# A change to a kernel

A Trainium2 kernel in Tile. Each change is traced through the code before it is run; then its result is given, and at the end why.

## The inputs

From the reference program:

~~~python
D_MODEL = 1024
BATCH = 1
SEQ = 2048
DEPTH = 1
CHUNK = 64
MIX_WIDTH = D_MODEL
HG_WIDTH = MIX_WIDTH // 2
HG_HEAD_DIM = 128
HG_HEADS = HG_WIDTH // HG_HEAD_DIM
S5_WIDTH = MIX_WIDTH - HG_WIDTH
S5_GROUP = 16
S5_GROUPS = S5_WIDTH // S5_GROUP
S5_STATE = 64
IN_WIDTH = 4 * HG_WIDTH + S5_WIDTH
D_FF = ((8 * D_MODEL // 3) + 127) // 128 * 128
CONV_WIDTH = 3
EPS = 1e-6
DT_MIN = 1e-3
DT_MAX = 1e-1
kernel_name = "hgrn2_s5_parallel_hybrid_block"
_drawn_inputs = setup_inputs
def setup_inputs(seed: int = 0) -> dict:
    key = jax.random.key(seed)
    ks = jax.random.split(key, 24)
    f32 = jnp.float32
    def nrm(k, shape, s):
        return jax.random.normal(k, shape, f32) * s
    def gain(k, shape):
        return 1.0 + 0.02 * jax.random.normal(k, shape, f32)
    a_im = jnp.broadcast_to(jnp.pi * jnp.arange(S5_STATE, dtype=f32), (DEPTH, S5_GROUPS, S5_STATE))
    return {
        "x": nrm(ks[0], (BATCH, SEQ, D_MODEL), 1.0),
        "in_norm_g": gain(ks[1], (DEPTH, D_MODEL)),
        "w_in": nrm(ks[2], (DEPTH, D_MODEL, IN_WIDTH), D_MODEL ** -0.5),
        "hg_lb": nrm(ks[3], (DEPTH + 1, HG_WIDTH), 0.1),
        "hg_norm_g": gain(ks[4], (DEPTH, HG_WIDTH)),
        "s5_a_re": -0.5 * jnp.exp(nrm(ks[5], (DEPTH, S5_GROUPS, S5_STATE), 0.02)),
        "s5_a_im": jnp.array(a_im),
        "s5_log_dt": jax.random.uniform(ks[6], (DEPTH, S5_GROUPS), f32, math.log(DT_MIN), math.log(DT_MAX)),
        "s5_b_re": nrm(ks[7], (DEPTH, S5_GROUPS, S5_STATE, S5_GROUP), (2 * S5_GROUP) ** -0.5),
        "s5_b_im": nrm(ks[8], (DEPTH, S5_GROUPS, S5_STATE, S5_GROUP), (2 * S5_GROUP) ** -0.5),
        "s5_c_re": nrm(ks[9], (DEPTH, S5_GROUPS, S5_GROUP, S5_STATE), S5_STATE ** -0.5),
        "s5_c_im": nrm(ks[10], (DEPTH, S5_GROUPS, S5_GROUP, S5_STATE), S5_STATE ** -0.5),
        "s5_d": nrm(ks[11], (DEPTH, S5_WIDTH), 1.0),
        "s5_w_glu": nrm(ks[12], (DEPTH, S5_WIDTH, S5_WIDTH), S5_WIDTH ** -0.5),
        "s5_b_glu": nrm(ks[13], (DEPTH, S5_WIDTH), 0.01),
        "w_out": nrm(ks[14], (DEPTH, MIX_WIDTH, D_MODEL), MIX_WIDTH ** -0.5),
        "ffn_norm_g": gain(ks[15], (DEPTH, D_MODEL)),
        "w_up": nrm(ks[16], (DEPTH, D_MODEL, 2 * D_FF), D_MODEL ** -0.5),
        "conv_w": nrm(ks[17], (DEPTH, CONV_WIDTH, 2 * D_FF), CONV_WIDTH ** -0.5),
        "conv_b": nrm(ks[18], (DEPTH, 2 * D_FF), 0.01),
        "w_down": nrm(ks[19], (DEPTH, D_FF, D_MODEL), D_FF ** -0.5),
        "final_norm_g": gain(ks[20], (D_MODEL,)),
    }
def setup_inputs(seed=0):
    import zlib
    import numpy as np
    out = dict(_drawn_inputs(seed))
    spreads = {}
    factors = {'in_norm_g': 2.828,
     'hg_norm_g': 6.844,
     's5_a_re': 8.0,
     's5_b_re': 3.457,
     's5_b_im': 3.448,
     's5_c_re': 3.442,
     's5_c_im': 3.46,
     's5_b_glu': 8.0,
     'ffn_norm_g': 4.178,
     'conv_b': 8.0,
     'final_norm_g': 2.953}
    for name, (base, spread) in spreads.items():
        noise = np.random.default_rng([zlib.crc32(name.encode()), seed]).standard_normal(out[name].shape)
        drawn = base * np.exp(spread * noise) if base else spread * noise
        out[name] = __import__('jax').numpy.asarray(drawn.astype(out[name].dtype))
    for name, factor in factors.items():
        out[name] = (out[name] * factor).astype(out[name].dtype)
    return out
~~~

## The kernel

This version passes the check below. Parts that the changes do not touch are left out, as marked.

~~~python
import math
from collections import defaultdict
from contextlib import ExitStack
import numpy as np
import concourse.bass as bass
from concourse import mybir
F32 = mybir.dt.float32
F32R = mybir.dt.float32r
I32 = mybir.dt.int32
AF = mybir.ActivationFunctionType
ALU = mybir.AluOpType
PSUM = bass.MemoryType.PSUM
DRAM = bass.MemoryType.DRAM
P = 128
SEQ = 2048
D = 1024
KT = D // P
HALF = 1024
BLK = 512
HEADS = 4
GROUPS = 32
PAIRS = 16
TS = 8
NCH = HALF // TS
NF = 22
# ... lines 26 to 37 left out
def _body(ctx, tc, A, out, dbg=None):
    nc = tc.nc
    VE, SC, GP, PE = nc.vector, nc.scalar, nc.gpsimd, nc.tensor
    dma = nc.sync.dma_start
    def tt(eng, o, a, b, op):
        eng.tensor_tensor(o, a, b, op=op)
    def mul(o, a, b, eng=VE):
        eng.tensor_tensor(o, a, b, op=ALU.mult)
    def add(o, a, b, eng=VE):
        eng.tensor_tensor(o, a, b, op=ALU.add)
    def sub(o, a, b, eng=VE):
        eng.tensor_tensor(o, a, b, op=ALU.subtract)
# ... lines 50 to 54 left out
    def stt(o, a, s, b, op0, op1, eng=VE):
        eng.scalar_tensor_tensor(o, a, s, b, op0=op0, op1=op1)
    dp = ctx.enter_context(tc.tile_pool(name="dram", bufs=1, space=DRAM))
# ... lines 58 to 60 left out
    h_d = dp.tile([SEQ, D], F32, name="h_d")
    gv_d = dp.tile([NF, P, SEQ], F32, name="gv_d")
# ... lines 63 to 65 left out
    sm = ctx.enter_context(tc.tile_pool(name="sm", bufs=2))
    xp = ctx.enter_context(tc.tile_pool(name="xp", bufs=4, side="right"))
# ... lines 68 to 71 left out
    def x_tile(dt=F32):
        return xp.tile([P, D], dt, tag="x", name="xt")
    def rsqrt_mean(ss, n, width, tag, out=None, pool=None):
        pool = pool or sm
        v = pool.tile([P, n], F32, tag=tag + "v", name="rs_v")
        ts(v, ss, 1.0 / width, ALU.mult, EPS, ALU.add)
        yi = pool.tile([P, n], I32, tag=tag + "i", name="rs_i")
        ts(yi, v.bitcast(I32), 1, ALU.logical_shift_right)
        y = out if out is not None else pool.tile([P, n], F32, tag=tag + "y", name="rs_y")
        ts(y.bitcast(I32), yi, -1.0, ALU.mult, float(0x5F3759DF), ALU.add)
        t = pool.tile([P, n], F32, tag=tag + "t", name="rs_t")
        for _ in range(3):
            stt(t, y, -0.5, y, ALU.mult, ALU.mult)
            mul(t, t, v)
            stt(y, t, 1.5, y, ALU.add, ALU.mult)
        return y
    def halves(t):
        return [t[:, 0:BLK], t[:, BLK:D]]
    def block_flips(xs, gcol, dst, pool, tag):
        def one(kt):
            ps = pool.tile([P, BLK], F32, tag=tag, name="ps_x")
            for i in range(4):
                PE.transpose(ps[:, i * P : (i + 1) * P], xs[i][kt // 4][:, (kt % 4) * P : (kt % 4 + 1) * P], ident)
            g = par[:, gcol + kt : gcol + kt + 1]
            h = dst[0][kt // 4][kt % 4]
            SC.activation(h, ps, AF.Copy, scale=g)
            stt(dst[1][kt // 4][kt % 4], ps, g, h.bitcast(F32), ALU.mult, ALU.subtract)
        return [(lambda kt=kt: one(kt)) for kt in range(KT)]
    def split(raw, h, l, eng=GP):
        SC.activation(h, raw, AF.Copy)
        sub(l, raw, h.bitcast(F32), eng)
# ... lines 103 to 112 left out
    with ExitStack() as p1:
# ... lines 114 to 116 left out
        wp = p1l.enter_context(tc.tile_pool(name="wp", bufs=2))
        sp = p1.enter_context(tc.tile_pool(name="sp", bufs=1, side="right"))
        hp = p1.enter_context(tc.tile_pool(name="hp", bufs=1, side="right"))
        ps_tr = p1.enter_context(tc.tile_pool(name="ps_tr", bufs=2, space=PSUM))
        ps_od = p1.enter_context(tc.tile_pool(name="ps_od", bufs=2, space=PSUM))
        def x_load(blk, tags=None):
            xs = []
            for j in range(4):
# ... lines 125 to 129 left out
                else:
                    for i in range(2):
                        xs.append(hp.tile([P, BLK], F32, tag=tags[j], name="xt_" + tags[j], bufs=2))
                        dma(xs[-1], src[:, i * BLK : (i + 1) * BLK])
            return xs
        def x_square(xs):
            acc = hp.tile([P, BLK], F32, tag="ks", name="xacc")
# ... lines 137 to 142 left out
        def x_rstd(acc):
            ps = ps_tr.tile([P, 4], F32, tag="tr", name="ps_ss")
            for i in range(4):
                PE.matmul(ps[:, i : i + 1], acc[:, i * P : (i + 1) * P], ones, start=True, stop=True)
            return rsqrt_mean(ps, 4, D, "x")
        def x_spread(r, tb):
# ... lines 149 to 152 left out
            SC.activation(rx[tb], ps.rearrange("p i t -> p (i t)"), AF.Copy)
        def x_split(xs, xn, k):
            g = par[:, C_ING + k : C_ING + k + 1]
            h = xn[0][k // 4][:, k % 4]
            SC.activation(h, xs[k], AF.Copy, scale=g)
            stt(xn[1][k // 4][:, k % 4], xs[k], g, h.bitcast(F32), ALU.mult, ALU.subtract)
        def load_w(cb, n=1, between=(), engs=(GP,)):
            raw = wp.tile([P, KT * P], F32, tag="wraw", name="wraw")
            wh = wp.tile([P, KT * P], F32R, tag="wh", name="wh")
            wl = wp.tile([P, KT * P], F32R, tag="wl", name="wl")
            for i in range(n):
                q = slice(i * D // n, (i + 1) * D // n)
                dma(raw[:, q], A["win"][cb].rearrange("p k c -> p (k c)")[:, q])
                split(raw[:, q], wh[:, q], wl[:, q], engs[i % len(engs)])
# ... lines 167 to 180 left out
        def dve_exp(o, x, n, tag):
# ... lines 182 to 187 left out
            stt(xc, k, -0.693359375, xc, ALU.mult, ALU.add)
            stt(xc, k, 2.12194440e-4, xc, ALU.mult, ALU.add)
            p = cs.tile([P, n], F32, tag=tag + "c", name="ex_c", bufs=1)
            ts(p, xc, EXP_C[7], ALU.mult)
            for i in range(6, 0, -1):
                stt(p, p, EXP_C[i], xc, ALU.add, ALU.mult)
            ki = cs.tile([P, n], I32, tag=tag + "d", name="ex_d", bufs=1)
            ts(ki, k, 127.0, ALU.add, 8388608.0, ALU.mult)
            stt(o, p, 1.0, ki.bitcast(F32), ALU.add, ALU.mult)
        def dve_sincos(co, si, ph, n, tag):
# ... lines 198 to 207 left out
            stt(r, k, -c1, ph, ALU.mult, ALU.add)
            stt(r, k, -c2, r, ALU.mult, ALU.add)
            stt(r, k, -c3, r, ALU.mult, ALU.add)
            mul(r2, r, r)
            ts(s, r2, 1.0 / 362880, ALU.mult)
            stt(s, s, -1.0 / 5040, r2, ALU.add, ALU.mult)
            stt(s, s, 1.0 / 120, r2, ALU.add, ALU.mult)
            stt(s, s, -1.0 / 6, r2, ALU.add, ALU.mult)
# ... lines 216 to 218 left out
            stt(c, c, 1.0 / 40320, r2, ALU.add, ALU.mult)
            stt(c, c, -1.0 / 720, r2, ALU.add, ALU.mult)
            stt(c, c, 1.0 / 24, r2, ALU.add, ALU.mult)
            stt(c, c, -0.5, r2, ALU.add, ALU.mult)
# ... lines 223 to 225 left out
            odd, sg = t("odd"), t("sg")
            ts(kb, ki, 1, ALU.bitwise_and)
            ts(odd, kb, 1.0, ALU.mult)
# ... lines 229 to 231 left out
            ts(ev, odd, -1.0, ALU.mult, 1.0, ALU.add)
            mul(a, s, ev)
            mul(b, c, odd)
# ... lines 235 to 237 left out
            mul(b, s, odd)
            sub(a, a, b)
            mul(co, a, sg)
        def cmul(o_re, o_im, ar, ai, br, bi, tmp, eng=VE, neg_im=False):
            mul(o_re, ar, br, eng)
            mul(tmp, ai, bi, eng)
            sub(o_re, o_re, tmp, eng)
            mul(o_im, ar, bi, eng)
            mul(tmp, ai, br, eng)
            if neg_im:
                stt(o_im, o_im, -1.0, tmp, ALU.mult, ALU.subtract, eng)
            else:
                add(o_im, o_im, tmp, eng)
# ... lines 251 to 285 left out
        def s5_params():
# ... lines 287 to 339 left out
            for _ in range(3):
# ... lines 341 to 343 left out
                stt(b[1], a[0], 2.0, a[1], ALU.mult, ALU.mult)
# ... lines 345 to 369 left out
        class S5:
            def __init__(self, hf, bt):
                self.hf, self.bt, self.p0 = hf, bt, 2 * bt
                self.pq = slice(2 * bt, 2 * bt + 2)
                self.cq = slice(hf * NCH, (hf + 1) * NCH)
            def prepare(self):
# ... lines 376 to 378 left out
                if self.hf:
# ... lines 380 to 391 left out
            def load_u(self):
                self.ug = sp.tile([P, 4, NCH], F32, tag="kr" if self.hf and self.bt % 2 else "ug", name="ug")
                c0 = 64 * self.bt
                dma(self.ug, u_d[c0 : c0 + 64, :, self.cq].rearrange("(g p) s c -> (p s) g c", g=4))
            def input_map(self):
                if self.hf:
# ... lines 398 to 403 left out
                SC.activation(self.tw, ps, AF.Copy)
# ... lines 405 to 441 left out
            def local_maps(self):
                pq, bt, p0 = self.pq, self.bt, self.p0
                self.tv = sp.tile([P, 2, 2, P], F32, tag="tv", name="tv", bufs=2)
                if self.hf:
# ... lines 446 to 458 left out
            def kernel_rows(self):
                pq, bt, p0 = self.pq, self.bt, self.p0
                self.mt = sp.tile([P, 2, 2, P], F32, tag="mt", name="mt")
                if self.hf:
                    dma(self.mt.rearrange("p g j c -> p (g j c)"), tb_d[bt, 3])
                else:
# ... lines 465 to 475 left out
                    SC.activation(kr[:, :, 128:256], kp, AF.Copy)
# ... lines 477 to 483 left out
                    for g2 in range(2):
                        dma(mr[:, g2].rearrange("p j s q -> p j (s q)"),
                            bass.AP(m.tensor, m.offset + 128 + g2 * 128 * (MS - 16), [[MS - 16, P], [256, 2], [1, P]]))
                        SC.activation(self.mt[:, g2].rearrange("p j (q s) -> p j s q", q=16), mr[:, g2], AF.Copy)
                    dma(tb_d[bt, 3], self.mt.rearrange("p g j c -> p (g j c)"))
            def output_map(self):
# ... lines 490 to 495 left out
                SC.activation(ys, y, AF.Copy)
# ... lines 497 to 502 left out
        class Unit:
            def __init__(self, h, hf, tb):
                self.h, self.tb = h, tb
                self.t0 = hf * HALF + tb * BLK
                self.first = hf == 0 and tb == 0
            def gate(self, ps_f):
# ... lines 509 to 513 left out
                SC.activation(kf, ff, AF.Sigmoid, scale=-1.0)
                SC.activation(ff, kf, AF.Identity, scale=lbn[:, h : h + 1], bias=ones)
                SC.activation(kf, kf, AF.Copy, scale=lb1[:, h : h + 1])
# ... lines 517 to 523 left out
            def keys(self):
# ... lines 525 to 531 left out
                for i in range(4):
                    SC.activation(kt[:, i, 1], kt[:, i, 0], AF.Copy, scale=self.e1[:, i])
                self.e12 = sm.tile([P, 4, 1], F32, tag="e12", name="e12")
                mul(self.e12, self.e1, self.e2)
            def query(self, ps_q):
# ... lines 537 to 539 left out
                for i in range(4):
                    SC.activation(qb[:, i, 1], qb[:, i, 2], AF.Copy, scale=self.e1[:, i])
            def scores(self):
# ... lines 543 to 554 left out
                for i in range(4):
                    SC.activation(self.ks[:, i], kt[:, i, 1:3].rearrange("p b t -> p (b t)"), AF.Copy, scale=self.e2[:, i])
            def value(self, ps_v):
                self.vt = hp.tile([P, BLK], F32, tag="vt", name="vt")
                SC.activation(self.vt, ps_v, AF.Copy)
            def flip(self, src, tag, bufs, scale=None):
# ... lines 561 to 564 left out
                if scale is None:
                    SC.activation(dst, ps, AF.Copy)
                else:
                    for i in range(4):
                        SC.activation(dst[:, i], ps[:, i], AF.Copy, scale=scale[:, i : i + 1])
# ... lines 570 to 574 left out
            def gatez(self, ps_g):
                self.gs = gs = hp.tile([P, BLK], F32, tag="gs", name="gs", bufs=2)
                z = hp.tile([P, BLK], F32, tag="on", name="z")
                mul(z, ps_g, rx[self.tb])
                SC.activation(gs, z, AF.Sigmoid)
                mul(gs, z, gs)
            def states(self):
# ... lines 582 to 587 left out
                if not self.first:
                    VE.tensor_copy(c0, c)
                for i in range(4):
                    dst = c if i == 3 else st[:, i]
                    src = c0 if i == 0 else st[:, i - 1]
                    if self.first and i == 0:
                        VE.tensor_copy(dst, pd[:, i])
                    else:
                        stt(dst, src, self.e12[:, i], pd[:, i], ALU.mult, ALU.add)
            def outputs(self):
                po = ps_od.tile([P, 4, P], F32, tag="od", name="ps_o")
                am = attms[self.tb]
                for i in range(4):
                    fresh = self.first and i == 0
# ... lines 602 to 605 left out
                ss = sm.tile([P, 4], F32, tag="oss", name="oss")
                junk = hp.tile([P, 4, P], F32, tag="vt", name="junk")
                for i in range(4):
                    SC.activation(junk[:, i], po[:, i], AF.Square, accum_out=ss[:, i : i + 1])
                r = rsqrt_mean(ss, 4, P, "o")
                self.on = on = hp.tile([P, 4, P], F32, tag="on", name="on")
                mul(on, po, r.unsqueeze(2).to_broadcast([P, 4, P]))
            def store(self):
# ... lines 614 to 618 left out
                stt(og, pt, par[:, C_HGG + h : C_HGG + h + 1], self.gs, ALU.mult, ALU.mult)
                dma(og_d[h * P : (h + 1) * P, self.t0 : self.t0 + BLK], og)
        GA = 2.0 * math.sqrt(2.0 / math.pi)
        def y_gelu(b):
            ys = []
            for j in range(2):
                y = x_tile()
# ... lines 626 to 629 left out
                w = x_tile()
                SC.activation(w, y, AF.Square)
                ts(w, w, GA * 0.044715, ALU.mult, GA, ALU.add)
                mul(w, w, y)
                SC.activation(w, w, AF.Sigmoid)
                mul(y, y, w)
                ys.append(y)
            return ys
        todo = defaultdict(list)
        def at(slot, fn, *args):
            todo[slot].append((fn, args))
        for hf in range(2):
            for h in range(HEADS):
                s0 = 40 * hf + 8 + 8 * h
                for tb in range(2):
                    u = Unit(h, hf, tb)
                    todo["unit", hf, h, tb] = u
# ... lines 647 to 653 left out
            for bt in range(8):
                s0 = 40 * hf + 10 + (27 * bt + 6) // 8
                b = S5(hf, bt)
# ... lines 657 to 670 left out
        def x_first(j):
            xt = x_tile()
# ... lines 673 to 679 left out
        acc = x_square(x0)
# ... lines 681 to 686 left out
        for hf in range(2):
            for n in range(40):
                slot = 40 * hf + n
# ... lines 690 to 698 left out
                if slot == 0:
                    x_spread(x_rstd(acc), 0)
                if n == 1:
                    if hf == 0:
                        x1 = x_load(1, ("k", "eb", "vn", "gs"))
# ... lines 704 to 706 left out
                    acc = x_square(x1)
                if n == 2:
                    r1 = x_rstd(acc)
# ... lines 710 to 719 left out
                if cb < 4:
# ... lines 721 to 725 left out
                    c0 = hf * NCH + tb * 64
                    dma(u_d[cb * P : (cb + 1) * P, :, c0 : c0 + 64], t)
                else:
                    h, kind = (cb - 4) // 4, (cb - 4) % 4
                    u = todo["unit", hf, h, tb]
                    (u.gate, u.query, u.value, u.gatez)[kind](ps)
                for fn, args in todo.pop(slot, ()):
# ... lines 733 to 735 left out
                if slot == 33:
                    acc = x_square(x0)
                if slot == 34:
                    r1 = x_rstd(acc)
                if slot == 73:
                    y0 = y_gelu(0)
                if slot == 77:
                    graw = []
                    for cb in range(4):
                        if cb % 2 == 0:
                            raw = x_tile()
                        graw.append(halves(raw)[cb % 2])
                        dma(graw[cb], A["wglu"][cb].rearrange("p k c -> p (k c)"))
                    oraw = {}
                    for kt in range(2):
                        raw = sp.tile([P, D], F32, tag="wt", name="oraw", bufs=2)
                        dma(raw, A["wout"][kt])
                        oraw[kt] = halves(raw)
                    for kt, tags in enumerate((("tw", "te"), ("zi", "z2"), ("z", "kr"), ("ug", "mt"), ("tv", "tv"), ("k", "k")), 2):
# ... lines 755 to 761 left out
        for cb in range(4):
            split(graw[cb], wg[0][cb], wg[1][cb])
        def y_split(y):
            gp = [wop.tile([P, 4, BLK], F32R, tag=f"g{p}", name=f"g{p}") for p in range(2)]
            for kt in range(4):
                split(y[kt // 2][:, (kt % 2) * BLK : (kt % 2 + 1) * BLK], gp[0][:, kt], gp[1][:, kt], VE)
# ... lines 768 to 776 left out
        def split_out(kt, raws, eng):
            for j in range(2):
                q = slice(j * BLK, (j + 1) * BLK)
                split(raws[j], wo[0][kt][:, q], wo[1][kt][:, q], eng)
        g0 = y_split(y0)
        wo = [[None] * KT, [None] * KT]
        for kt in (2, 3, 4, 5, 0, 1, 6, 7):
            for p in range(2):
                wo[p][kt] = wop.tile([P, D], F32R, name=f"wo{p}{kt}")
# ... lines 786 to 788 left out
        for n, slot in enumerate(sorted(k for k in todo if not isinstance(k, tuple))):
            for fn, args in todo[slot]:
                fn(*args)
            pglu.append(glu_mm(g0, n, *((ps_pj, "pj") if n < 2 else (ps_s5, "s5"))))
# ... lines 793 to 795 left out
        while len(pglu) < 4:
            n = len(pglu)
            pglu.append(glu_mm(g0, n, *((ps_pj, "pj") if n < 2 else (ps_s5, "s5"))))
# ... lines 799 to 804 left out
    fa = ctx.enter_context(tc.tile_pool(name="fa", reuse_waits="tile", bufs=1, side="right"))
    mx = p2.enter_context(tc.tile_pool(name="mx", reuse_waits="tile", bufs=2, side="right"))
    p2.enter_context(p2w)
    ps_o = p2.enter_context(tc.tile_pool(name="ps_o", reuse_waits="tile", bufs=4, space=PSUM))
    def og_parts(b):
        parts = [[], []]
        for h in range(HEADS):
            if h % 2 == 0:
                og = x_tile()
            oq = og[:, (h % 2) * BLK : (h % 2 + 1) * BLK]
            dma(oq, og_d[h * P : (h + 1) * P, b * BLK : (b + 1) * BLK])
            for p in range(2):
                parts[p].append(mx.tile([P, BLK], F32R, tag=f"m{p}{h}", name="ogp", bufs=1))
            split(oq, parts[0][h], parts[1][h], VE if b == 0 and h < 2 else GP)
        return parts
    def glu_out(y, cb, ps, parts):
        z = mx.tile([P, BLK], F32, tag="junk" if cb % 2 else "z", name="z", bufs=1)
        SC.activation(z, ps, AF.Sigmoid, bias=par[:, C_BGL + cb : C_BGL + cb + 1])
# ... lines 823 to 826 left out
        SC.activation(hv, zv, AF.Copy)
        sub(zp[1].rearrange("p (c s) -> p c s", s=TS), zv, hv.bitcast(F32))
        for p in range(2):
            parts[p].append(zp[p])
    def out_tile(b, i, parts, ss, weave=(), then=None):
        weave = list(weave)
        t0 = b * BLK + i * P
        xt = mx.tile([P, D], F32, tag="x2", name="x2")
        dma(xt, A["x"][t0 : t0 + P, :])
        tq = slice(i * P, (i + 1) * P)
        pss = [ps_o.tile([P, BLK], F32, tag="o", name="ps_out") for _ in range(2)]
        for kt in range(KT):
            for lp, rp, first, last in ((0, 0, kt == 0, False), (0, 1, False, False), (1, 0, False, kt == KT - 1)):
                for nh in range(2):
                    PE.matmul(pss[nh], parts[lp][kt][:, tq], wo[rp][kt][:, nh * BLK : (nh + 1) * BLK],
                              start=first, stop=last)
            if weave and kt % 2:
                weave.pop(0)()
        if then:
            then()
        for nh in range(2):
# ... lines 848 to 850 left out
            SC.activation(junk, xt[:, q], AF.Square, accum_out=ss[:, nh, i : i + 1])
        dma(h_d[t0 : t0 + P, :], xt)
    def h_load(blk):
        hs = []
        for i in range(4):
            t = 4 * blk + i
            ht = x_tile()
            dma(ht, h_d[t * P : (t + 1) * P, :])
            SC.activation(ht, ht, AF.Copy, scale=rst[:, t : t + 1])
            hs.append(halves(ht))
# ... lines 861 to 863 left out
    MAKE = ("P1", "P5", "P6", "P2", "P7", "P3", "P4")
    def unit_weights(g, v):
        pool = W3["pool"]
        made, tmp = {}, {}
        def put(k, s, eng):
            h = pool.tile([P, BLK], F32R, tag="wh", name="uh", bufs=8)
            l = pool.tile([P, BLK], F32R, tag="wl", name="ul", bufs=8)
            split(s, h, l, eng)
            made[k] = (h, l)
        def summed(k, a, b, op, eng):
            s = tmp[k] = pool.tile([P, BLK], F32, tag="st", name="us", bufs=3)
            tt(GP, s, a, b, op)
            put(k, s, eng)
        ops = {
            "P1": lambda: put("P1", g[0], VE),
            "P5": lambda: summed("P5", v[0], v[1], ALU.add, GP),
            "P6": lambda: summed("P6", tmp["P5"], g[0], ALU.subtract, VE),
            "P2": lambda: put("P2", g[1], GP),
            "P7": lambda: summed("P7", g[0], v[0], ALU.subtract, VE),
            "P3": lambda: summed("P3", g[1], tmp["P6"], ALU.subtract, VE),
            "P4": lambda: put("P4", v[1], VE),
        }
        return made, [ops[k] for k in MAKE]
    def raw_up(f):
        raws = []
        for j in range(2):
            raw = W3["pool"].tile([P, D], F32, tag="raw", name="uraw", bufs=3)
            dma(raw, A["wup"][2 * f + j].rearrange("p k c -> p (k c)"))
            raws.append(halves(raw))
        return raws
    def first_up():
        p2w.close()
        W3["pool"] = p3w.enter_context(tc.tile_pool(name="fw", reuse_waits="tile", bufs=2))
        r = W3["raw"]
# ... lines 898 to 905 left out
    for b in range(4):
        ss = sm.tile([P, 2, 4], F32, tag="hss", name="hss")
# ... lines 908 to 910 left out
        else:
            W3["raw"] = []
            for j in range(4):
                raw = mx.tile([P, BLK], F32, tag=f"z{j % 2}{j // 2}", name="uraw")
                dma(raw, A["wup"][j // 2].rearrange("p k c -> p (k c)")[:, (j % 2) * BLK : (j % 2 + 1) * BLK])
                W3["raw"].append(raw)
# ... lines 917 to 919 left out
        for i in range(4):
            out_tile(b, i, parts[b], ss, weave[4 * i : 4 * i + 4], first_up if (b, i) == (3, 3) else None)
# ... lines 922 to 927 left out
            elif i == 1:
# ... lines 929 to 933 left out
        add(ss[:, 0], ss[:, 0], ss[:, 1])
        rsqrt_mean(ss[:, 0], 4, D, "h", out=rst[:, 4 * b : 4 * b + 4])
    p2.close()
    if dbg == 2:
        dma(out["h"], h_d)
        p3w.close()
        return
    with ExitStack() as p3:
# ... lines 942 to 947 left out
        def wide():
            return fx.tile([P, HALF + 2], F32, tag="cv", name="cv")
# ... lines 950 to 954 left out
        def token_sums(xs, first, tok):
            tok.update({k: [[t[:, q] for q in range(4)] for t in
                            (fb.tile([P, 4, BLK], F32R, tag=f"{k}{p}", name=f"t{k}{p}") for p in "hl")]
                        for k in ("T1", "T2", "T3", "T4", "B22")})
            b = {}
            def gained(q, j):
# ... lines 961 to 963 left out
                SC.activation(b[q][:, j * BLK : (j + 1) * BLK], flip(xs, kt), AF.Copy,
                              scale=par[:, C_FFG + kt : C_FFG + kt + 1])
            def part(k, q, s, eng):
                split(s, tok[k][0][q], tok[k][1][q], eng)
            def sums(q):
                b12, b22 = b[q][:, 0:BLK], b[q][:, BLK:D]
                h11, l11 = (first[p][0][q].bitcast(F32) for p in range(2))
                h21, l21 = (first[p][1][q].bitcast(F32) for p in range(2))
                t12, t34 = wide(), wide()
                t1, t2, t3, t4 = t12[:, 0:BLK], t12[:, BLK:D], t34[:, 0:BLK], t34[:, BLK:D]
# ... lines 974 to 984 left out
            def one(q, j):
                gained(q, j)
                if j:
                    sums(q)
            return [(lambda q=q, j=j: one(q, j)) for q in range(4) for j in range(2)]
        FACTOR = {"P1": "B11", "P2": "B21", "P3": "B22", "P4": "T4", "P5": "T1", "P6": "T2", "P7": "T3"}
        NORMAL = ("P1", "P5", "P6", "P2", "P7", "P3", "P4")
        EDGE = ("P1", "P2", "P5", "P6", "P3", "P7", "P4")
        def product(ps, w, t, fresh, weave=()):
            weave = list(weave)
            for kt in range(4):
                a = w[0][:, kt * P : (kt + 1) * P]
                b = w[1][:, kt * P : (kt + 1) * P]
                for l, r, first, end in ((a, t[0], kt == 0, False), (a, t[1], False, False), (b, t[0], False, kt == 3)):
                    PE.matmul(ps, l, r[kt], start=(fresh and first), stop=end, skip_group_check=not fresh)
                if weave:
                    weave.pop(0)()
        def conv(hf, cb, cin):
            if hf == 0:
                GP.memset(cin[:, 0:2], 0.0)
                GP.tensor_copy(halo[:, cb], cin[:, HALF : HALF + 2])
            else:
                GP.tensor_copy(cin[:, 0:2], halo[:, cb])
            c = wide()[:, 0:HALF]
            tap = [par[:, C_CW + 44 * j + cb : C_CW + 44 * j + cb + 1] for j in range(3)]
            SC.activation(c, cin[:, 2 : HALF + 2], AF.Identity, scale=tap[2], bias=par[:, C_CB + cb : C_CB + cb + 1])
            stt(c, cin[:, 1 : HALF + 1], tap[1], c, ALU.mult, ALU.add)
            stt(c, cin[:, 0:HALF], tap[0], c, ALU.mult, ALU.add)
            return c
        def unit(hf, f, w, tok, order, after, weave):
            bank = {k: ps_c.tile([P, BLK], F32, tag=k, name="ps_" + k) for k in ("u", "v", "w")}
            cg, cv = wide(), wide()
            lo, hi = slice(2, BLK + 2), slice(BLK + 2, HALF + 2)
            u, v, p2_ = bank["u"], bank["v"], bank["w"]
            done = {
                "P1": lambda: SC.activation(cg[:, lo], u, AF.Copy),
                "P5": lambda: SC.activation(cv[:, hi], v, AF.Copy),
                "P6": lambda: SC.activation(cg[:, hi], u, AF.Copy),
                "P2": lambda: add(cg[:, lo], cg[:, lo], p2_),
                "P7": lambda: add(cv[:, hi], cv[:, hi], u),
                "P3": lambda: add(cg[:, hi], cg[:, hi], v),
                "P4": lambda: SC.activation(cv[:, lo], u, AF.Copy),
            }
            home = {"P1": u, "P6": u, "P7": u, "P4": u, "P5": v, "P3": v, "P2": p2_}
            seen, gate = set(), None
            for k in order:
                product(home[k], w[k], tok[FACTOR[k]], k in ("P1", "P5", "P2"), weave.get(k, ()))
                done[k]()
                seen.add(k)
                if gate is None and {"P1", "P2", "P3", "P5", "P6"} <= seen:
                    gate = conv(hf, 2 * f, cg)
                    SC.activation(gate, gate, AF.Silu)
                if after:
# ... lines 1038 to 1044 stand in the diff
        tok = {}
        first_block(tok, hn[0])
        sums = token_sums(hs, hn[0], tok)
        w = W3["w"]
        for hf in range(2):
            for f in range(NF):
                last = f == NF - 1
                if not (hf and last):
                    raws = raw_up((f + 1) % NF)
                    w_next, ops = unit_weights(*raws)
                else:
                    w_next, ops = None, []
                weave = {}
                if f == 0:
                    weave = {"P1": sums[0:4], "P2": sums[4:8]}
                elif last and hf == 0:
                    hs = h_load(2)
                    nxt = first_tiles()
                    fl = block_flips(hs, C_FFG, nxt, ps_c, "x")
                    weave = {"P5": fl[0:2], "P6": fl[2:4], "P3": fl[4:6], "P7": fl[6:8]}
                unit(hf, f, w, tok, EDGE if f == 0 or last else NORMAL, ops, weave)
                w = w_next
                if last and hf == 0:
                    hs = h_load(3)
                    tok = {}
# ... lines 1070 to 1095 stand in the diff
            slots["w"] += 1
            if n < 8:
                return [fa.tile([P, BLK], F32R, tag=f"n{p}{n // 4}{n % 4}", name="d" + p) for p in "hl"]
            return [fd.tile([P, BLK], F32R, tag=f"d{p}{n}", name="d" + p) for p in "hl"]
        def v_pair():
            return [fd.tile([P, 2, BLK // 2], F32R, tag="g" + p, name="gv" + p, bufs=NV) for p in "hl"]
        def down_weights(fs):
            made, raw, src = {}, [], {}
            def load():
                for f in fs:
                    raw.append(halves(x_tile()))
                    dma(raw[-1][0], A["wdown"][f][:, 0:BLK])
                    dma(raw[-1][1], A["wdown"][f][:, BLK:D])
            def sums():
                (b11, b12), (b21, b22) = raw
                t1, t2, t4 = (fd.tile([P, BLK], F32, tag="ws", name="ws", bufs=6) for _ in range(3))
                sub(t1, b12, b11, GP)
                sub(t2, b22, t1, GP)
                sub(b12, b22, b12, GP)
                sub(t4, b21, t2, GP)
                src.update(P1=b11, P2=b21, P3=b22, P4=t4, P5=t1, P6=t2, P7=b12)
            def put(k):
# ... lines 1118 to 1131 stand in the diff
                split(t, *made[k], eng)
            def summed(k, a, b, op):
                tmp[k] = fd.tile([P, 2, H2], F32, tag="gs", name="gs", bufs=3)
                tt(eng, tmp[k], a, b, op)
                put(k, tmp[k], VE)
            ops = {
                "P1": lambda: put("P1", raw[0][0], VE),
                "P5": lambda: summed("P5", raw[0][1], raw[1][1], ALU.add),
                "P6": lambda: summed("P6", tmp["P5"], raw[0][0], ALU.subtract),
                "P2": lambda: put("P2", raw[1][0], VE),
                "P7": lambda: summed("P7", raw[0][0], raw[0][1], ALU.subtract),
                "P3": lambda: summed("P3", raw[1][0], tmp["P6"], ALU.subtract),
                "P4": lambda: put("P4", raw[1][1], VE),
            }
            return made, load, ops
        HOME = {"P1": "u", "P6": "u", "P7": "u", "P4": "u", "P5": "v", "P3": "v", "P2": "w"}
        TO = {"P1": (0, 0), "P6": (0, 1), "P7": (1, 1), "P4": (1, 0), "P5": (1, 1), "P3": (0, 1), "P2": (0, 0)}
        def banks():
            return {k: ps_d.tile([P, 2, BLK], F32, tag=k, name="ps_d" + k, bufs=n) for k, n in (("u", 2), ("v", 1), ("w", 1))}
        def one_product(k, ps, i, wds, gv):
            fresh = k in ("P1", "P5", "P2")
            gh, gl = gv[k]
            n = 0
            for j in range(2):
                wh, wl = wds[j][k]
                for l, r in ((gh, wh), (gh, wl), (gl, wh)):
                    PE.matmul(ps[:, i], l[:, j, i * P : (i + 1) * P], r, start=(fresh and n == 0), stop=(n == 5),
                              skip_group_check=not fresh)
                    n += 1
        def chunk(c, wds, gv, after):
            bank = banks()
            for k in MAKE:
                ps = bank[HOME[k]]
                for i in range(2):
                    one_product(k, ps, i, wds, gv)
                m, nh = TO[k]
                q = slice(nh * BLK, (nh + 1) * BLK)
                add(accs[c][m][:, :, q], accs[c][m][:, :, q], ps)
                for op in after.get(k, ()):
                    op()
        def last_chunk(c, wds, gv):
            bank = banks()
            order = [(k, 0) for k in ("P1", "P2", "P5", "P6", "P3", "P7")] + [("P1", 1), ("P4", 0)]
            order += [(k, 1) for k in ("P2", "P5", "P6", "P3", "P7", "P4")]
            for k, i in order:
                ps = bank[HOME[k]]
                one_product(k, ps, i, wds, gv)
                m, nh = TO[k]
                q = slice(nh * BLK, (nh + 1) * BLK)
                a = accs[c][m][:, i, q]
                add(a, a, ps[:, i])
                if k == "P3":
                    squares(4 * c + i, last=i == 1)
                elif k == "P4" or (k == "P7" and i == 1):
                    squares(4 * c + 2 + i, None if i == 0 else nh, last=True)
        at = {"tiles": [], "ss": None}
        late = []
        def squares(t, half=None, last=False):
            if at["ss"] is None:
                at["ss"] = sf.tile([P, 2, 4], F32, tag="fss", name="fss")
            n, ss, a = len(at["tiles"]), at["ss"], acc_of(t)
            junk = x_tile()
            if half is None:
                SC.activation(junk, a, AF.Square, accum_out=ss[:, 0, n : n + 1])
            else:
                q = slice(half * BLK, (half + 1) * BLK)
                SC.activation(junk[:, q], a[:, q], AF.Square, accum_out=ss[:, half, n : n + 1])
                if half:
                    return
                add(ss[:, 0, n : n + 1], ss[:, 0, n : n + 1], ss[:, 1, n : n + 1])
            at["tiles"].append(t)
            if last:
# ... lines 1204 to 1226 stand in the diff
            ps = ps_d.tile([P, 2, BLK], F32, tag="uvw"[t % 3], name="ps_dn", bufs=2 if t % 3 == 0 else 1)
            terms = [(j, lp, rp) for j in range(2) for lp, rp in ((0, 0), (0, 1), (1, 0))]
            for n, (j, lp, rp) in enumerate(terms):
# ... lines 1230 to 1238 stand in the diff
                raw = x_tile()
                dma(raw, A["wdown"][f])
                ws.append([])
                for q in halves(raw):
                    ws[-1].append(w_pair())
# ... lines 1244 to 1310 stand in the diff
    c = np.ascontiguousarray
    a["x"] = c(f["x"][0])
    a["xt"] = c(f["x"][0].reshape(4, BLK, 4, 2, P).transpose(0, 2, 4, 3, 1).reshape(4, 4, P, D))
    w = f["w_in"][0].reshape(KT, P, 20, P).transpose(2, 1, 0, 3)
    order = [16, 17, 18, 19]
    for h in range(HEADS):
        order += [4 + h, h, 8 + h, 12 + h]
    a["win"] = c(w[order])
    wu = f["w_up"][0].reshape(KT, P, 44, P).transpose(2, 1, 0, 3)
    inter = [i // 2 + NF * (i % 2) for i in range(44)]
    a["wup"] = c(wu[inter])
    a["wglu"] = c(f["s5_w_glu"][0].reshape(4, P, 4, P).transpose(2, 1, 0, 3))
    a["wout"] = c(f["w_out"][0].reshape(KT, P, D))
    a["wdown"] = c(f["w_down"][0].reshape(NF, P, D))
    cols = lambda v: v.reshape(-1, P).T
    cw = f["conv_w"][0].reshape(3, 44, P)[:, inter].transpose(2, 0, 1).reshape(P, 3 * 44)
    cb = f["conv_b"][0].reshape(44, P)[inter].T
    a["par"] = c(np.concatenate(
        [cols(f["hg_norm_g"][0]),
         cols(f["hg_lb"][0]), cols(f["hg_lb"][1]), cols(f["s5_b_glu"][0]), cols(f["ffn_norm_g"][0]), cols(f["in_norm_g"][0]), cw, cb], axis=1))
    pair = lambda v: v.reshape(PAIRS, 2, 64, *v.shape[2:]).transpose(1, 2, 0, *range(3, v.ndim + 1)).reshape(
        P, PAIRS, *v.shape[2:])
    ld = np.broadcast_to(f["s5_log_dt"][0][:, None], (GROUPS, 64))
    a["s5a"] = c(np.stack([pair(f["s5_a_re"][0]), pair(f["s5_a_im"][0]), pair(ld)], axis=1))
    a["s5b"] = c(np.stack([pair(f["s5_b_re"][0]), pair(f["s5_b_im"][0])], axis=1))
    a["s5c"] = c(np.stack([pair(f["s5_c_re"][0].transpose(0, 2, 1)), pair(f["s5_c_im"][0].transpose(0, 2, 1))], axis=1))
    a["s5d"] = c(f["s5_d"][0].reshape(PAIRS, 2, 16).transpose(1, 2, 0).reshape(32, PAIRS))
    a["fing"] = c(np.broadcast_to(f["final_norm_g"][None, :], (P, D)))
# ... lines 1339 to 1347 left out
def kernel(**inputs):
# ... lines 1349 to 1354 left out
    for name, a in arrays.items():
        feed[f"in_{name}_dram"] = a
        args[name] = nc.dram_tensor(f"in_{name}_dram", a.shape, mybir.dt.from_np(a.dtype), kind="ExternalInput").ap()
    out = nc.dram_tensor("out_0_dram", (SEQ, D), F32, kind="ExternalOutput").ap()
# ... lines 1359 to 1362 left out
    return r.results[0]["out_0_dram"].reshape(1, SEQ, D)
~~~

## The check

Each version is built for the chip and then run in the instruction-level simulator with its race detector on. The run must end, and the outputs must be finite and agree with the reference within bounds. A version can fail by a data race, a semaphore race, a deadlock, NaN or inf, wrong values, a read of memory that it has not written, or a refusal by the build. The simulator fills memory that was never written with NaN and refuses most reads of bytes that still belong to an earlier tile. Tile gives a tile its slot at its first write; tiles of one tag take their slots in the order in which the code first writes them, while other ready work may be reordered; a deadlock over slots is found when the kernel is built.

## Change 1, to the kernel above

~~~diff
--- before.py
+++ after.py
@@ -1038,7 +1038,7 @@
                     after.pop(0)()
             val = conv(hf, 2 * f + 1, cv)
             mul(val, gate, val)
-            dma(gv_d[f, :, hf * HALF : (hf + 1) * HALF], val)
+            (GP.dma_start if hf and f == NF - 1 else dma)(gv_d[f, :, hf * HALF : (hf + 1) * HALF], val)
         def first_block(tok, first):
             tok["B11"] = [first[p][0] for p in range(2)]
             tok["B21"] = [first[p][1] for p in range(2)]
@@ -1070,26 +1070,25 @@
                     first_block(tok, nxt)
                     sums = token_sums(hs, nxt, tok)
         pa.close()
-        NG, NW, NV = 5, 16, 8
+        NW, NV = 16, 8
         sf = p3.enter_context(tc.tile_pool(name="sf", bufs=2))
         fd = p3.enter_context(tc.tile_pool(name="fd", reuse_waits="tile", bufs=1))
         ps_d = p3.enter_context(tc.tile_pool(name="ps_d", reuse_waits="tile", bufs=1, space=PSUM))
         accs = []
-        def load_acc():
-            for c in range(4):
-                accs.append([fd.tile([P, 2, D], F32, tag=f"acc{c}{m}", name="accp") for m in range(2)])
-                for m in range(2):
-                    t0 = (4 * c + 2 * m) * P
-                    dma(accs[c][m], h_d[t0 : t0 + 2 * P, :].rearrange("(i p) d -> p i d", p=P))
+        def load_acc(c):
+            for m in range(2):
+                t0 = (4 * c + 2 * m) * P
+                dma(accs[c][m], h_d[t0 : t0 + 2 * P, :].rearrange("(i p) d -> p i d", p=P))
         def acc_of(t):
             return accs[t // 4][t % 4 // 2][:, t % 2]
         for n in range(8, NW):
             for p in "hl":
                 fd.tile([P, BLK], F32R, tag=f"d{p}{n}", name="d" + p)
-        fd.tile([P, 2, BLK // 2], F32, tag="gs", name="gs", bufs=3)
+        fd.tile([P, 2, BLK // 2], F32R, tag="gh", name="gvh", bufs=NV)
+        for c in range(4):
+            accs.append([fd.tile([P, 2, D], F32, tag=f"acc{c}{m}", name="accp") for m in range(2)])
         fd.tile([P, 2, BLK], F32, tag="gr", name="graw", bufs=2)
-        for p in "hl":
-            fd.tile([P, 2, BLK // 2], F32R, tag="g" + p, name="gv" + p, bufs=NV)
+        fd.tile([P, 2, BLK // 2], F32R, tag="gl", name="gvl", bufs=NV)
         slots = {"w": 0}
         def w_pair():
             n = slots["w"] % NW
@@ -1118,14 +1117,14 @@
                 made[k] = w_pair()
                 split(src[k], *made[k], VE)
             return made, load, sums, put
-        def gated_tokens(g, c, eng):
+        def gated_tokens(pairs, c, eng):
             made, raw, tmp = {}, [], {}
             H2 = BLK // 2
             def load():
                 for odd in range(2):
                     r = fd.tile([P, 2, BLK], F32, tag="gr", name="graw", bufs=2)
                     for j in range(2):
-                        dma(r[:, j], gv_d[2 + 4 * g + 2 * j + odd, :, c * BLK : (c + 1) * BLK])
+                        dma(r[:, j], gv_d[2 + 2 * pairs[j] + odd, :, c * BLK : (c + 1) * BLK])
                     raw.append((r[:, :, 0:H2], r[:, :, H2:BLK]))
             def put(k, t, eng):
                 made[k] = v_pair()
@@ -1204,23 +1203,24 @@
                 late.append((at["tiles"], ss))
                 at["tiles"], at["ss"] = [], None
         def scale(tiles, ss, split_last=False):
-            n = len(tiles)
-            r = rsqrt_mean(ss[:, 0, 0:n], n, D, f"f{n}", pool=sf)
-            for j, t in enumerate(tiles):
+            n, r = len(tiles), []
+            def one(j, t):
                 a = acc_of(t)
                 o = out[t * P : (t + 1) * P, :]
                 if split_last and j == n - 1:
                     for k in range(2):
                         q = slice(k * BLK, (k + 1) * BLK)
-                        stt(a[:, q], a[:, q], r[:, j : j + 1], fing[:, q], ALU.mult, ALU.mult)
+                        stt(a[:, q], a[:, q], r[0][:, j : j + 1], fing[:, q], ALU.mult, ALU.mult)
                         dma(o[:, q], a[:, q])
-                elif n == 4 and j < 2:
-                    SC.activation(a, a, AF.Copy, scale=r[:, j : j + 1])
+                elif n == 4 and j % 2:
+                    SC.activation(a, a, AF.Copy, scale=r[0][:, j : j + 1])
                     mul(a, a, fing, GP)
                     dma(o, a)
                 else:
-                    stt(a, a, r[:, j : j + 1], fing, ALU.mult, ALU.mult)
+                    stt(a, a, r[0][:, j : j + 1], fing, ALU.mult, ALU.mult)
                     dma(o, a)
+            return [lambda: r.append(rsqrt_mean(ss[:, 0, 0:n], n, D, f"f{n}", pool=sf))] + [
+                (lambda j=j, t=t: one(j, t)) for j, t in enumerate(tiles)]
         def down(t, gv, wd):
             tq = slice(t % 4 * P, (t % 4 + 1) * P)
             acc = acc_of(t)
@@ -1230,9 +1230,6 @@
                 for nh in range(2):
                     PE.matmul(ps[:, nh], gv[j][lp][:, tq], wd[j][nh][rp], start=(n == 0), stop=(n == 5))
             add(acc, acc, ps.rearrange("p n d -> p (n d)"))
-        items = [(g, c) for g in range(NG) for c in range(4)]
-        wsets = [[down_weights((2 + 4 * g + 2 * j, 3 + 4 * g + 2 * j)) for j in range(2)] for g in range(NG)]
-        gsets = [gated_tokens(g, c, VE if c == 0 else GP) for g, c in items]
         def plain_weights():
             ws = []
             for f in range(2):
@@ -1244,67 +1241,100 @@
                     split(q, *ws[-1][-1], VE)
             return ws
         def plain_tokens(c):
-            gs = []
-            raw = fd.tile([P, 2, BLK], F32, tag="gr", name="graw", bufs=2)
+            raw = x_tile().rearrange("p (f t) -> p f t", f=2) if c < 2 else fd.tile(
+                [P, 2, BLK], F32, tag="gr", name="graw", bufs=2)
             for f in range(2):
                 dma(raw[:, f], gv_d[f, :, c * BLK : (c + 1) * BLK])
-                pair = [t.rearrange("p j t -> p (j t)") for t in v_pair()]
-                split(raw[:, f], *pair, VE)
-                gs.append(pair)
-            return gs
-        first_w, first_g = plain_weights(), [plain_tokens(0)]
-        load_acc()
+            def ready():
+                gs = []
+                for f in range(2):
+                    pair = [t.rearrange("p j t -> p (j t)") for t in v_pair()]
+                    split(raw[:, f], *pair, VE)
+                    gs.append(pair)
+                return gs
+            return ready
+        NS = 20
+        first = [0, 0] + [2 * (n // 4 + 1) for n in range(16)] + [0, 0]
+        second = [2 * (n // 4) + 1 for n in range(NS)]
+        steps = list(zip(first, second))
+        made = {}
+        def weights_of(i, n):
+            made[i, n] = down_weights((2 + 2 * i, 3 + 2 * i))
+            return made[i, n]
+        now = [None, None]
+        comes = {}
+        for n in range(1, NS):
+            for j in range(2):
+                if steps[n][j] != steps[n - 1][j]:
+                    comes[n] = j
+        begin = [weights_of(steps[0][j], 0) for j in range(2)]
+        now = [w[0] for w in begin]
+        gsets = [gated_tokens(p, n % 4, VE if n == 0 else GP) for n, p in enumerate(steps)]
+        first_w, first_g = plain_weights(), [plain_tokens(0), plain_tokens(1)]
+        first_g[0] = first_g[0]()
+        load_acc(0)
         for c in range(4):
             for i in range(4):
                 down(4 * c + i, first_g[c], first_w)
                 if i == 0:
                     if c < 3:
-                        first_g.append(plain_tokens(c + 1))
+                        first_g[c + 1] = first_g[c + 1]()
                     if c < 2:
-                        wsets[0][c][1]()
-                        wsets[0][c][2]()
+                        load_acc(c + 1)
+                        begin[c][1]()
+                        begin[c][2]()
+                        first_g.append(plain_tokens(c + 2))
                     if c == 2:
+                        load_acc(3)
                         gsets[0][1]()
                 if c >= 2:
                     for k in MAKE[4 * (c - 2) + i : 4 * (c - 2) + i + 1]:
                         for j in range(2):
-                            wsets[0][j][3](k)
-                        if c == 3 and i == 2:
-                            for k2 in MAKE:
-                                gsets[0][2][k2]()
+                            begin[j][3](k)
+                    if (c, i) == (3, 2):
+                        for k in MAKE:
+                            gsets[0][2][k]()
         fing = None
-        for n, (g, c) in enumerate(items):
+        coming = None
+        for n in range(NS):
+            c = n % 4
             after = defaultdict(list)
-            if n + 1 < len(items):
+            if n + 1 < NS:
                 gsets[n + 1][1]()
                 for k in MAKE:
                     after[k].append(gsets[n + 1][2][k])
-            if g + 1 < NG:
-                for j in range(2):
-                    if c == 0:
-                        wsets[g + 1][j][1]()
-                    elif c == 1 + j:
-                        after["P2"].append(wsets[g + 1][j][2])
-                    if c == 2:
-                        after["P4"].append(lambda j=j: wsets[g + 1][j][3]("P1"))
-                    elif c == 3:
-                        for k, k2 in zip(MAKE, MAKE[1:]):
-                            after[k].append(lambda j=j, k2=k2: wsets[g + 1][j][3](k2))
-            elif c == 0:
+            if n + 2 in comes or n + 1 in comes:
+                if n + 2 in comes:
+                    coming = weights_of(steps[n + 2][comes[n + 2]], n + 2)
+                    coming[1]()
+                    after["P2"].append(coming[2])
+                    after["P3"].append(lambda w=coming: w[3]("P1"))
+                    after["P4"].append(lambda w=coming: w[3]("P5"))
+                if n + 1 in comes:
+                    w = made[steps[n + 1][comes[n + 1]], n + 1]
+                    for k, k2 in zip(MAKE, MAKE[2:]):
+                        after[k].append(lambda w=w, k2=k2: w[3](k2))
+            if n == NS - 4:
                 fing = x_tile()
                 dma(fing, A["fing"])
-            ws = [w[0] for w in wsets[g]]
-            if g == NG - 1 and c == 3:
-                last_chunk(c, ws, gsets[n][0])
+            if n == NS - 1:
+                while late:
+                    for op in scale(*late.pop(0)):
+                        op()
+                last_chunk(c, now, gsets[n][0])
             else:
                 if late:
-                    after["P5"].append(lambda: scale(*late.pop(0)))
-                chunk(c, ws, gsets[n][0], after)
-                if g == NG - 1:
+                    for k, op in zip(("P5", "P5", "P2", "P7", "P3"), scale(*late.pop(0))):
+                        after[k].append(op)
+                chunk(c, now, gsets[n][0], after)
+                if n >= NS - 4:
                     for i in range(4):
                         squares(4 * c + i, last=i == 3)
+            if n + 1 in comes:
+                now[comes[n + 1]] = made[steps[n + 1][comes[n + 1]], n + 1][0]
         while late:
-            scale(*late.pop(0), split_last=not late)
+            for op in scale(*late.pop(0), split_last=not late):
+                op()
 def _layout(inp):
     f = {k: np.asarray(v) for k, v in inp.items()}
     a = {}
~~~

### Trace

1. The hunks, in order.
 - The last gated tile (`hf` 1, `f` 21) goes to `gv_d` through `GP.dma_start`.
 - `load_acc` takes a chunk. The placeholder tiles of `fd` change order, with `gh` early, `acc` before `gr`, and no early `gs`.
 - `gated_tokens` takes a pair list instead of `g`.
 - `scale` returns a list of closures.
 - `plain_tokens` loads first and splits later. Its raw is an `x` tile for c 0 and 1, and a `gr` tile for c 2 and 3.
 - The main loop becomes 20 steps with weight sets replaced one at a time through `steps`, `comes`, `made` and `now`. Tags touched include `n..`/`d..` (the `w_pair` ring, 16 pairs), `ws`, `x`, `gr`, `gs`, `gh`, `gl`, and the banks `u`, `v`, `w`.

2. GP DMA. Source and destination are both F32, SBUF to a DRAM tile, so no cast is involved, and the Trainium skill lets the Pool queue issue plain copies. The later reads of `gv_d[21]` are tracked on the DRAM tile. Nothing found.

3. Schedule coverage. `first` is 0,0, then 2 for n=2..5, 4 for 6..9, 6 for 10..13, 8 for 14..17, then 0,0. `second` is 1,3,5,7,9, four steps each. Pair 0 meets chunks 0,1 (n=0,1) and 2,3 (n=18,19). Pair 2 meets 2,3,0,1. Each of the ten pairs meets each chunk once, and `2 + 2 * pairs[j] + odd` reaches 21. The sums are complete.

4. Accumulator loads. `load_acc(0)` precedes the loop, and `load_acc(c + 1)` runs at c=0,1 with i=0. `load_acc(3)` runs at c=2. Each precedes the first `down` on its chunk, so the adds read loaded data.

5. Plain tokens. `first_g` starts as [list, ready1]. At c=0, index 1 is resolved and index 2 appended; at c=1, index 2 is resolved and index 3 appended; at c=2, index 3 is resolved. `x_tile()` is [P, 1024], and the rearrange gives [P, 2, 512]. Four `x` tiles hold the two plain weights and tokens 0 and 1. `begin[0]` takes the first two once they are split, and `begin[1]` takes the other two after their splits. The `gr` raws of tokens 2 and 3 are split before `gsets[0][1]()` needs both slots. This closes.

6. `comes`: n=2→0, 4→1, 6→0, 8→1, 10→0, 12→1, 14→0, 16→1, 18→0. At even n the new set is loaded and P1, P5 are made. At odd n, `zip(MAKE, MAKE[2:])` makes P6 after P1, P2 after P5, P7 after P6, P3 after P2, and P4 after P7. All seven factors exist before the switch. Do they fit the ring?

7. Ring positions, from `n = slots["w"] % NW` with NW 16. `plain_weights` takes counts 0..3. The loop `for j in range(2): begin[j][3](k)` interleaves sets A (pair 0) and B (pair 1):
 - A.P1 4, B.P1 5, A.P5 6, B.P5 7, A.P6 8, B.P6 9, A.P2 10, B.P2 11
 - A.P7 12, B.P7 13, A.P3 14, B.P3 15, A.P4 0, B.P4 1.
 The count is then 18. Slots 0 and 1 are written at (3,2) while `down(15)` still reads the plain weights. That write can simply wait, because `down(15)` needs nothing from it.

8. Set C (pair 2, for n=2). At n=0, C.P1 takes slot 2 and C.P5 slot 3, both plain weights that are finished with. At n=1, C.P6 takes slot 4 (A.P1, last read in n=1's P1, just issued). C.P2 takes slot 5, C.P7 slot 6, C.P3 slot 7, and C.P4 slot 8. Slots 5 and 7 hold B.P1 and B.P5. B is `second` for n=0..3, since `now[1]` changes only after n=3. So chunks 2 and 3 still read both tiles, through `wds[j][k]` with j=1.

9. Is that only a delay? The tags are `n{p}{n // 4}{n % 4}` in `fa` with bufs=1, so slot 7 is one tile per part. C.P3's split cannot write until B.P5 is released, which needs chunk 3's P5 product. Could reordered PE work run chunk 3's P5 early? P5's home is `v`, and `banks()` gives `v` one buffer. Chunk 3's `v` tile needs chunk 2's `v` tile released. Chunk 2's `v` tile also holds P3 (`"P3": "v"`), and its last reader is the `add` after P3. Chunk 2's P3 product at j=0 reads C.P3. The circle is: C.P3 write → B.P5 release → chunk 3 P5 → `v` bank → chunk 2 P3 → C.P3 write. No order of ready work breaks it.

10. The slot 5 case alone might be escaped, because `u` has two buffers and chunk 3's P1 could in principle run early. Slot 7 cannot be escaped that way. In the old loop both sets changed together at c=3, each slot pair being rewritten after the final reads of that A and B factor, so the interleaving did no harm there. The ring itself is unchanged in the diff.

11. Could it be a stale read instead of a wait? Slot 0 in step 7 shows a tile written ahead of an older tile's last reader in program order, in code that passes. The slot is therefore held until all accessors finish, and the slot 7 conflict is a circular wait.

12. The rest. `gated_tokens` still makes 7 pairs against NV 8, each after the matching product of the current chunk. `scale` yields five closures for n=4, zipped with five keys; the rsqrt is first, and within P5 the list keeps order. P5, P2, P7, P3 follow MAKE order P5, P6, P2, P7, P3, so `r[0]` exists. `mul(a, a, fing, GP)` is SBUF only. `fing` is loaded at n=16, and `scale` is first used at n=17. Before `last_chunk`, `late` is drained. No second fault stands out.

13. Weighing: the schedule arithmetic and loads are sound, but the first staggered replacement runs over slots 5 and 7 of a set with two chunks left to serve. The slot 7 cycle is independent of timing and is met when slots are assigned during the build. The forecast is a deadlock over slots.

Verdict before the run: it deadlocks (chance of passing: 4 in 100).

### Result

The version deadlocked.

~~~text
DeadlockException: Deadlock detected!
Tile dh_15750 (needed by I-15752, InstActivation from kernel.py::101) is waiting for a slot of tag 'nh13' of pool 'fa' (bufs=1); all of that tag's slots are held by dh_15336.
Tile dh_16086 (needed by I-16088, InstActivation from kernel.py::101) is waiting for a slot of tag 'dh15' of pool 'fd' (bufs=1); all of that tag's slots are held by dh_15424.
Tile dh_16279 (needed by I-16281, InstActivation from kernel.py::101) is waiting for a slot of tag 'nh01' of pool 'fa' (bufs=1); all of that tag's slots are held by dh_15446.
Tile dh_16332 (needed by I-16334, InstActivation from kernel.py::101) is waiting for a slot of tag 'nh03' of pool 'fa' (bufs=1); all of that tag's slots are held by dh_15653.
Tile dh_16309 (needed by I-16311, InstActivation from kernel.py::101) is waiting for a slot of tag 'nh02' of pool 'fa' (bufs=1); all of that tag's slots are held by dh_15632.
Tile dh_16355 (needed by I-16357, InstActivation from kernel.py::101) is waiting for a slot of tag 'nh10' of pool 'fa' (bufs=1); all of that tag's slots are held by dh_15683.
Tile dh_16399 (needed by I-16401, InstActivation from kernel.py::101) is waiting for a slot of tag 'nh12' of pool 'fa' (bufs=1); all of that tag's slots are held by dh_15729.
Tile ps_dv_15977 (needed by I-16000, InstMatmult from kernel.py::1157) is waiting for a slot of tag 'v' of pool 'ps_d' (bufs=1); all of that tag's slots are held by ps_dv_15826.
Tile dh_16376 (needed by I-16378, InstActivation from kernel.py::101) is waiting for a slot of tag 'nh11' of pool 'fa' (bufs=1); all of that tag's slots are held by dh_15706.
Tile xt_16448 (needed by I-16449, InstDMACopy from kernel.py::1106) is waiting for a slot of tag 'x' of pool 'xp' (bufs=4); all of that tag's slots are held by xt_15509, xt_16132, xt_16135, xt_16445.
Tile dh_16592 (needed by I-16594, InstActivation from kernel.py::101) is waiting for a slot of tag 'dh8' of pool 'fd' (bufs=1); all of that tag's slots are held by dh_15773.
[cut]
~~~

## Trying a fix

Step 9 found this fault. `nh13` is its slot 7: `dh_15750` is C.P3, its holder `dh_15336` is B.P5, and `ps_dv_15977` waits behind `ps_dv_15826`. The list is cut. The repair gives A and B contiguous ring stretches, since only the starting order interleaves them.

~~~diff
--- before.py
+++ after.py
@@ -1289,7 +1289,7 @@
                         gsets[0][1]()
                 if c >= 2:
-                    for k in MAKE[4 * (c - 2) + i : 4 * (c - 2) + i + 1]:
-                        for j in range(2):
-                            begin[j][3](k)
+                    m = 2 * (4 * (c - 2) + i)
+                    for j, k in [(j, k) for j in range(2) for k in MAKE][m : m + 2]:
+                        begin[j][3](k)
                     if (c, i) == (3, 2):
                         for k in MAKE:
~~~

A takes slots 4 to 10, B takes 11 to 15, 0 and 1. C then takes 2 and 3, then 4 to 8 just after the A factor in each is last read; D takes 9 and 10, then 11 to 15, and later sets repeat this. Both `sums` precede all puts, and B.P3 and B.P4 merely wait for `down(15)`. The `x`, `gr` and `ws` counts close. A fault behind the cut list or in the new `fd` placement remains the risk. Chance of passing: 88 in 100.

The patched version passed the check.

The run confirms that separate ring stretches for A and B end the slot cycle and that no second fault stops the check; the patched version was not run on a chip. The patch cures the fault. It removes a circular wait and keeps the staggered replacement whole. It gives up only the early making of B's first factors, two per `down` as before. No other printed place deals two sets alternately.

## Why change 1 failed

A ring slot can be rewritten only after the last reader of the tile in it, so a new tile may land on a live one only if that tile's last reader does not itself wait, directly or through other waits, on the new tile. Sets that retire at different steps stay clear of this when their slots retire in the order in which the ring hands them out and the ring has slots enough for the tiles that are live together. The message shows the holding, and `slots["w"] % NW` gives the order. Before the change, A and B were replaced together, factor by factor, with the same interleaving, so each new factor met a spare slot or one whose last reader had already been issued.

On a chip. The build stops while the instructions are being ordered, so no program exists and nothing reaches a chip.

The trace in hindsight. Steps 8 and 9 decided it, and their slots and links hold on recount. Step 10's open point is settled too: `dh_15706` already holds `nh11`, so slot 5 had been released, likely by an early P1 of n=3 in the second `u` buffer. Step 11's reading, a wait and not a stale read, is borne out by the message. The patched version, which changes only the order in which the starting factors are dealt, passed, so the rest of the change hid no second fault from the check.

To carry over. When sets that share one slot ring stop being replaced together and are replaced one at a time, recount which live tile each new allocation lands on. Then check whether that tile's last reader waits on the new tile, directly or through any chain of waits, such as one over a single-buffer bank.
